# A change to a kernel

A Trainium2 kernel in Tile for eight cores. Each change is traced through the code before it is run; then its result is given, and at the end why.

## The inputs

From the reference program:

~~~python
D_MODEL = 1024
BATCH = 1
SEQ = 1024
DEPTH = 1
HEAD_DIM = 64
FOX_HEADS = D_MODEL // 2 // HEAD_DIM
RWKV_HEADS = D_MODEL // 2 // HEAD_DIM
FOX_WIDTH = FOX_HEADS * HEAD_DIM
RWKV_WIDTH = RWKV_HEADS * HEAD_DIM
D_MIX = FOX_WIDTH + RWKV_WIDTH
Q_BLOCK = 128
RMS_EPS = 1e-6
LNX_EPS = 64e-5
DECAY_LORA = max(32, int(round(1.8 * D_MODEL ** 0.5 / 32)) * 32)
ICLR_LORA = max(32, int(round(1.8 * D_MODEL ** 0.5 / 32)) * 32)
GATE_LORA = max(32, int(round(0.6 * D_MODEL ** 0.8 / 32)) * 32)
FOX_SPLITS = [FOX_WIDTH, FOX_WIDTH, FOX_WIDTH, FOX_WIDTH, FOX_HEADS, FOX_HEADS, FOX_HEADS]
RWKV_SPLITS = [RWKV_WIDTH, RWKV_WIDTH, RWKV_WIDTH, DECAY_LORA, ICLR_LORA, GATE_LORA]
FOX_COLS = sum(FOX_SPLITS)
RWKV_COLS = sum(RWKV_SPLITS)
D_IN_PROJ = FOX_COLS + RWKV_COLS
FORGET_BIAS_MEAN = 3.0
N_EXPERTS = 64
N_GROUPS = 8
TOPK_GROUPS = 4
TOP_K = 6
D_EXPERT = 256
D_SHARED = 256
ROUTED_SCALE = 2.5
EXPERT_BLOCK = 256
kernel_name = "hybrid_fox_rwkv7_moe_adaln"
~~~

The reference program's inputs, by name, type and shape, before any split over the cores:

~~~text
x: bfloat16 [1, 1024, 1024]
c: bfloat16 [1, 1024]
norm1_g: bfloat16 [1, 1024]
norm2_g: bfloat16 [1, 1024]
ada_w: bfloat16 [1, 1024, 6144]
ada_b: bfloat16 [1, 6144]
w_in: bfloat16 [1, 1024, 3896]
w_out: bfloat16 [1, 1024, 1024]
fox_qn_g: bfloat16 [1, 8, 64]
fox_kn_g: bfloat16 [1, 8, 64]
fox_on_g: bfloat16 [1, 8, 64]
fox_forget_b: bfloat16 [1, 8]
rw_mu: bfloat16 [1, 1824]
rw_w0: bfloat16 [1, 512]
rw_decay_up: bfloat16 [1, 64, 512]
rw_a0: bfloat16 [1, 512]
rw_iclr_up: bfloat16 [1, 64, 512]
rw_gate_up: bfloat16 [1, 160, 512]
rw_k_k: bfloat16 [1, 512]
rw_k_a: bfloat16 [1, 512]
rw_r_k: bfloat16 [1, 8, 64]
rw_lnx_g: bfloat16 [1, 512]
rw_lnx_b: bfloat16 [1, 512]
router_w: bfloat16 [1, 1024, 64]
router_bias: bfloat16 [1, 64]
exp_w_gate: bfloat16 [1, 64, 1024, 256]
exp_w_up: bfloat16 [1, 64, 1024, 256]
exp_w_down: bfloat16 [1, 64, 256, 1024]
sh_w_gate: bfloat16 [1, 1024, 256]
sh_w_up: bfloat16 [1, 1024, 256]
sh_w_down: bfloat16 [1, 256, 1024]
final_g: bfloat16 [1024]
~~~

## The kernel

This version passes the check below. Parts that the changes do not touch are left out, as marked.

~~~python
import numpy as np
import concourse.bass as bass
from concourse import mybir
from concourse.kernels.custom_comms.mesh import (
    tile_mesh_allgather_device,
    tile_mesh_alltoall_device,
    tile_mesh_reducescatter_device,
)
F32 = mybir.dt.float32
BF = mybir.dt.bfloat16
AF = mybir.ActivationFunctionType
OP = mybir.AluOpType
AX = mybir.AxisListType
R8 = ("core_a", "core_b", "hbm")
GROUPS = [list(range(8))]
DEC = float(np.exp(-0.5))
DUMPS = None
def input_shard_spec():
    vec = (None, R8)
    head = (None, R8, None)
    return {
        "ada_w": (None, None, R8),
# ... lines 23 to 38 left out
def kernel(tc, ins, outs):
    nc = tc.nc
    V, S, G, T, SY = nc.vector, nc.scalar, nc.gpsimd, nc.tensor, nc.sync
    pid = SY.partition_id()
    def dump(name, tile_ap, shape, dt=F32):
        if DUMPS is not None:
            d = nc.dram_tensor("dbg_" + name, list(shape), dt)
            SY.dma_start(out=d.ap() if hasattr(d, "ap") else d[:], in_=tile_ap)
            DUMPS["dbg_" + name] = 1
    def act(out, in_, func, bias=None, scale=None):
        kw = {}
        if bias is not None:
            kw["bias"] = bias
        if scale is not None:
            kw["scale"] = scale
        return S.activation(out=out, in_=in_, func=func, **kw)
    def tt(out, a, b, op, eng=None):
        return (eng or V).tensor_tensor(out=out, in0=a, in1=b, op=op)
    def stt(out, a, s, b, op0, op1):
        return V.scalar_tensor_tensor(out=out, in0=a, scalar=s, in1=b, op0=op0, op1=op1)
    def ts(out, a, s1, op0, s2=None, op1=None, eng=None):
        kw = {"op1": op1} if op1 is not None else {}
        return (eng or V).tensor_scalar(out=out, in0=a, scalar1=s1, scalar2=s2, op0=op0, **kw)
    eye = np.eye(128, dtype=np.float32)
    i_, j_ = np.meshgrid(np.arange(128), np.arange(128), indexing="ij")
# ... lines 64 to 69 left out
    for L in range(7):
        b = 1 << L
        m = ((i_ // (2 * b)) == (j_ // (2 * b))) & ((i_ // b) % 2 == 0) & ((j_ // b) % 2 == 1)
        lvl.append((m.T if L else m).astype(np.float32))
    iota = np.repeat(np.arange(128, dtype=np.float32)[None, :], 128, axis=0)
    tt0 = np.repeat(np.arange(128, dtype=np.float32)[:, None], 16, axis=1)
    r128 = np.repeat((128.0 * np.arange(8, dtype=np.float32))[None, :], 128, axis=0)
    cent = np.tile(np.eye(64, dtype=np.float32) - 1.0 / 64, (2, 1))
    cbf = np.concatenate([eye, ones_bd, mask_q, mask_k, incl, strict] + lvl + [iota, tt0, r128, cent], axis=1)
    w65 = np.zeros((128, 64), np.float32)
    w65[:64] = 1.0 / 64
# ... lines 81 to 91 left out
    misc[[32, 35], 6] = 1.0
    ar64 = np.repeat(np.arange(64, dtype=np.float32)[None, :], 128, axis=0)
    cf32 = np.concatenate([eye, w65, misc, selm_, ones_bd, incl, ar64], axis=1)
    from contextlib import ExitStack
    with ExitStack() as top:
        pool = lambda name, bufs=1, **k: top.enter_context(tc.tile_pool(name=name, bufs=bufs, **k))
        cst = pool("cst")
        pers = pool("pers")
        cb = cst.tile([128, cbf.shape[1]], BF, name="cb")
        cf = cst.tile([128, cf32.shape[1]], F32, name="cf")
        K = lambda n: cb[:, n * 128 : (n + 1) * 128]
        IDB, ONES, MQ, MK, INCL, STRICT = [K(n) for n in range(6)]
        LV = [K(6 + n) for n in range(7)]
        IOTA = K(13)
        TT0 = cb[:, 1792 : 1792 + 14]
        R128 = cb[:, 1808:1816]
        CENT = cb[:, 1816:1880]
        all1 = cst.tile([128, 128], BF, name="all1")
        G.memset(all1[:], 1.0)
        ALL1 = all1[:]
        IDF = cf[:, 0:128]
        W65 = cf[:65, 128:192]
        EPS6, EPSL, ONEF, TRASH, SCL, QSC = (cf[:, 192 + q : 193 + q] for q in range(6))
        SELF = cf[32:64, 200:328]
        FSEL = cf[32:64, 198:199]
        ONESF = cf[:, 328:456]
        INCLF = cf[:, 456:584]
        AR64 = cf[:, 584:648]
        late = pool("late")
        w_out = late.tile([128, 8, 1024], BF, name="w_out")
        mod = pers.tile([128, 48], F32, name="mod")
        gain2 = pers.tile([128, 8], F32, name="gain2")
        yT = pers.tile([128, 1024], BF, name="yT")
        NS = 3
        ep = pool("ep")
        h2d = nc.dram_tensor("h2d", [1024, 1024], BF)
        parts = [nc.dram_tensor("partd", [1152, 1024], BF)]
        x_own = ep.tile([128, 1024], BF, name="x_own")
        rwt = ep.tile([128, 8, 64], BF, name="rwt")
        rwf = ep.tile([128, 8, 64], F32, name="rwf")
        rsh = ep.tile([128, 64], F32, name="rsh")
        rbias = ep.tile([128, 64], BF, name="rbias")
        fing = ep.tile([128, 1024], BF, name="fing")
        g2bc = ep.tile([128, 1024], F32, name="g2bc")
        gbc = late.tile([128, 3072], F32, name="gbc")
        g1bc, gn2bc, sh2bc = (gbc[:, q * 1024 : (q + 1) * 1024] for q in range(3))
        with tc.tile_pool(name="ps1", bufs=4, space=bass.MemoryType.PSUM) as ps1, tc.tile_pool(name="pp", bufs=1) as pp:
            front(nc, tc, ins, pid, dict(locals()))
            dump("yT", yT[:], [128, 1024], BF)
        ps = pool("ps", bufs=2, space=bass.MemoryType.PSUM)
        def big(shape=(128, 1024), dt=F32, name="pbig"):
            return ps.tile(list(shape), dt, tag="big", name=name)
        def sml(shape=(128, 512), dt=F32, name="psml"):
            return ps.tile(list(shape), dt, tag="sml", bufs=4, name=name)
        SYNC = mybir.DependencyInfo(mybir.DependencyClass.Sync, mybir.DependencyReason.DATA)
        window = []
        def load_expert(bufs, ei, after=None, win=False):
            lo, hi, wd = bufs
            f = lambda n: ins[n][0, bass.ds(ei, 1)].rearrange("a r n -> (a r) n").rearrange("(k p) n -> p k n", p=128)
            q = []
            for o, n in ((0, "exp_w_gate"), (256, "exp_w_up")):
                if hi is None:
                    q.append((lo[:, :, o : o + 256], f(n)))
                else:
                    q.append((lo[:, :, o : o + 256], f(n)[:, 0:4, :]))
                    q.append((hi[:, :, o : o + 256], f(n)[:, 4:8, :]))
            q.append((wd, f("exp_w_down")))
            for o, s in q:
                d = SY.dma_start(out=o, in_=s)
                if after is not None:
                    tc.add_manual_dep(d.ins, after.ins.name, SYNC, reason="bulk load order")
                if win:
                    if len(window) >= 2:
                        tc.add_manual_dep(d.ins, window[-2].ins.name, SYNC, reason="bulk load window")
                    window.append(d)
            gu = (lambda k: lo[:, k, :]) if hi is None else (lambda k: (hi if k >= 4 else lo)[:, k % 4, :])
            return gu, wd
        def slots_e(q):
            t = [late.tile([128, 2048], BF, tag=f"EA{3 * q + s}", name="we") for s in range(3)]
            g = [t[s][:].rearrange("p (a n) -> p a n", a=4) for s in range(2)]
            return g[0], g[1], t[2][:].rearrange("p (a n) -> p a n", a=2)
        def slots_w():
            wgu = wxb.tile([128, 8, 512], BF, tag="wgu", name="wgu")
            wd = wxb.tile([128, 2, 1024], BF, tag="wd", name="wd")
            return wgu[:], None, wd[:]
        wts_e = {e: load_expert(slots_e(e), pid * 8 + e) for e in range(3)}
        yin = late.tile([128, 8, 128], BF, name="yin")
        tile_mesh_alltoall_device(tc, yin[:], yT[:].rearrange("p (s t) -> p s t", s=8), replica_groups=GROUPS)
        lp = pool("lp")
        wxb = pool("wxb", bufs=3)
        swg = lp.tile([128, 8, 512], BF, name="swg")
        swd = lp.tile([128, 2, 1024], BF, name="swd")
        px = [sml(name="px") for _ in range(2)]
        x1 = lp.tile([128, 1024], F32, name="x1")
        x1g = lp.tile([128, 1024], F32, name="x1g")
        x1T = lp.tile([128, 8, 128], F32, name="x1T")
        st = lp.tile([128, 8], F32, name="st")
        jk = lp.tile([128, 1024], BF, name="jk")
        H2 = [slice(0, 512), slice(512, 1024)]
        m0 = None
        pwm = ps.tile([128, 512], F32, tag="big", bufs=4, name="pwm")
        for _ in range(8):
            T.matmul(pwm[:, 0:512], lhsT=IDB, rhs=cb[:, 0:512], start=True, stop=True)
        for hf, h in enumerate(H2):
            for k in range(8):
                mm = T.matmul(px[hf][:], lhsT=yin[:, k, :], rhs=w_out[:, k, h], start=(k == 0), stop=(k == 7))
                m0 = m0 or mm
            if hf == 0:
                wts_e[5] = load_expert(slots_w(), pid * 8 + 5, after=m0)
                for o, n in ((swg[:, :, 0:256], "sh_w_gate"), (swg[:, :, 256:512], "sh_w_up"), (swd[:], "sh_w_down")):
                    d = SY.dma_start(out=o, in_=ins[n][0].rearrange("(k p) n -> p k n", p=128))
                    tc.add_manual_dep(d.ins, mm.ins.name, SYNC, reason="bulk load order")
            tt(x1[:, h], px[hf][:], g1bc[:, h], OP.mult)
            tt(x1[:, h], x1[:, h], x_own[:, h], OP.add)
            S.activation(out=jk[:, h], in_=x1[:, h], func=AF.Square, accum_out=st[:, hf : hf + 1])
            tt(x1g[:, h], x1[:, h], gn2bc[:, h], OP.mult, eng=G)
        dump("x1", x1[:], [128, 1024])
        tt(st[:, 0:1], st[:, 0:1], st[:, 1:2], OP.add)
        act(st[:, 1:2], st[:, 0:1], AF.Ln, bias=EPS6, scale=1.0 / 1024)
        act(st[:, 1:2], st[:, 1:2], AF.Exp, scale=-0.5)
        rstd = st[:, 1:2]
        h2tok = lp.tile([128, 1024], BF, name="h2tok")
        def h2ag(hf):
            tile_mesh_allgather_device(tc, h2d[:, H2[hf]], h2tok[:, H2[hf]], "R p f -> S (R p) f", replica_groups=GROUPS, stream=f"h2{hf}")
        ts(x1g[:, H2[0]], x1g[:, H2[0]], rstd, OP.mult, eng=G)
        tt(h2tok[:, H2[0]], x1g[:, H2[0]], sh2bc[:, H2[0]], OP.add, eng=G)
        h2ag(0)
        for hf in range(2):
            ph = sml([128, 4, 128], F32, "ph2")
            for q in range(4):
                T.transpose(ph[:, q, :], x1[:, (4 * hf + q) * 128 : (4 * hf + q + 1) * 128], IDF)
            (V.tensor_copy if hf else S.copy)(out=x1T[:, 4 * hf : 4 * hf + 4, :], in_=ph[:])
        pr = sml([128, 64], F32, "pr")
        for k in range(8):
            T.matmul(pr[:], lhsT=x1T[:, k, :], rhs=rwf[:, k, :], start=(k == 0), stop=(k == 7))
        sc = lp.tile([128, 64], F32, name="sc")
        stt(sc[:], pr[:], rstd, rsh[:], OP.mult, OP.add)
        lex = act(sc[:], sc[:], AF.Exp, scale=-1.0)
        for q in range(12):
            wm = T.matmul(pwm[:, 0:512], lhsT=IDB, rhs=cb[:, 0:512], start=True, stop=True)
            if q == 0:
                tc.add_manual_dep(wm.ins, lex.ins.name, SYNC, reason="keep the array clock up")
        pre2 = S.preload_act_table_set("silu_and_others")
        tc.add_manual_dep(pre2.ins, lex.ins.name, SYNC, reason="table order")
        ts(sc[:], sc[:], 1.0, OP.add)
        V.reciprocal(out=sc[:], in_=sc[:])
        sel = lp.tile([128, 64], F32, name="sel")
        tt(sel[:], sc[:], rbias[:], OP.add)
        t8 = lp.tile([128, 8, 8], F32, name="t8")
        for g in range(8):
            V.max(out=t8[:, g, :], in_=sel[:, g * 8 : g * 8 + 8])
        gsc = lp.tile([128, 8], F32, name="gsc")
        tt(gsc[:], t8[:, :, 0], t8[:, :, 1], OP.add)
        g8 = lp.tile([128, 8], F32, name="g8")
        V.max(out=g8[:], in_=gsc[:])
        gm = lp.tile([128, 8], F32, name="gm")
        ts(gm[:], gsc[:], g8[:, 3:4], OP.is_ge)
        ts(gm[:], gm[:], 1.0, OP.subtract, 1e30, OP.mult)
        selm = lp.tile([128, 64], F32, name="selm")
        tt(selm[:].rearrange("p (g e) -> p g e", g=8), sel[:].rearrange("p (g e) -> p g e", g=8), gm[:].unsqueeze(2).broadcast_to([128, 8, 8]), OP.add)
        e8 = lp.tile([128, 8], F32, name="e8")
        V.max(out=e8[:], in_=selm[:])
        em = lp.tile([128, 64], F32, name="em")
        wsum = lp.tile([128, 1], F32, name="wsum")
        stt(em[:], selm[:], e8[:, 5:6], sc[:], OP.is_ge, OP.mult)
        V.reduce_sum(out=wsum[:], in_=em[:], axis=AX.X)
        V.reciprocal(out=wsum[:], in_=wsum[:])
        wf = lp.tile([128, 64], F32, name="wf")
        wfi = ts(wf[:], em[:], wsum[:], OP.mult, 2.5, OP.mult)
        dump("wts", wf[:], [128, 64], F32)
        wall = lp.tile([128, 8, 64], F32, name="wall")
        tile_mesh_allgather_device(tc, wall[:], wf[:], "R p f -> S p R f", replica_groups=GROUPS, stream="wt")
        h2i = stt(h2tok[:, H2[1]], x1g[:, H2[1]], rstd, sh2bc[:, H2[1]], OP.mult, OP.add)
        tc.add_manual_dep(h2i.ins, wfi.ins.name, SYNC, reason="weights go first")
        h2ag(1)
        M = lp.tile([128, 8, 64], BF, name="M")
        RH = lp.tile([128, 8, 14, 5], BF, name="RH")
        G.memset(RH[:, :, :, 2], 1.0)
        G.tensor_copy(out=RH[:, :, :, 0], in_=TT0.unsqueeze(1).broadcast_to([128, 8, 14]))
        G.tensor_copy(out=RH[:, :, :, 1], in_=R128.unsqueeze(2).broadcast_to([128, 8, 14]))
        mi = ts(M[:], wall[:], 0.0, OP.is_gt)
        wq = late.tile([128, 8, 1024], BF, tag="w_out", name="wq")
        wts_e[3] = load_expert((wq[:, 0:4, :].rearrange("p a (b n) -> p (a b) n", b=2), None, wq[:, 4:6, :]), pid * 8 + 3, after=mi, win=True)
        wr4 = late.tile([128, 6, 1024], BF, tag="gbc", name="wr4")
        wts_e[4] = load_expert((wr4[:, 0:4, :].rearrange("p a (b n) -> p (a b) n", b=2), None, wr4[:, 4:6, :]), pid * 8 + 4, after=mi, win=True)
        h2b = lp.tile([128, 8, 128], BF, name="h2b")
        Mf = M[:].rearrange("p r e -> p (r e)")
        pP = sml([128, 512], F32, "pP")
        T.matmul(pP[:], lhsT=STRICT, rhs=Mf, start=True, stop=False)
        for s in range(1, 8):
            T.matmul(pP[:, s * 64 : 512], lhsT=ALL1, rhs=Mf[:, 0 : 512 - 64 * s], start=False, stop=(s == 7))
        pC = sml([128, 64], F32, "pC")
        for r in range(8):
            T.matmul(pC[:], lhsT=ALL1, rhs=M[:, r, :], start=(r == 0), stop=(r == 7))
        phb = sml([128, 8, 128], BF, "phb")
        for k in range(8):
            T.transpose(phb[:, k, :], h2tok[:, k * 128 : (k + 1) * 128], IDB)
        S.copy(out=h2b[:], in_=phb[:])
        pos1 = lp.tile([128, 8, 64], F32, name="pos1")
        stt(pos1[:].rearrange("p r e -> p (r e)"), pP[:], 1.0, Mf, OP.add, OP.mult)
        pidv = V.partition_id()
        posb = lp.tile([128, 8, 8], BF, name="posb")
        ts(posb[:], pos1[:, :, bass.ds(pidv * 8, 8)], -1.0, OP.add)
        wmy = lp.tile([128, 8, 8], F32, name="wmy")
        V.tensor_copy(out=wmy[:], in_=wall[:, :, bass.ds(pidv * 8, 8)])
        NX = 6
        NJ = 8 + NX
        V.tensor_copy(out=RH[:, :, 0:8, 3], in_=wmy[:])
        tt(RH[:, :, 0:8, 4], wmy[:], RH[:, :, 0:8, 3], OP.subtract)
        idxg = lp.tile([128, NJ], mybir.dt.int32, name="idxg")
        idxs = lp.tile([128, NJ], mybir.dt.int32, name="idxs")
        wsl = lp.tile([128, NJ], F32, name="wsl")
        def slots(js, lpp):
            n = len(js)
            pI = sml([128, n, 8], F32, "pI")
            for q, j in enumerate(js):
                oh = lpp.tile([128, 8, 128], BF, name="oh", bufs=2)
                pj = posb[:, :, j] if j < 8 else posxb[:, :, j - 8]
                tt(oh[:], pj.unsqueeze(2).broadcast_to([128, 8, 128]), IOTA.unsqueeze(1).broadcast_to([128, 8, 128]), OP.is_equal)
                for r in range(8):
                    T.matmul(pI[:, q, 0:5], lhsT=oh[:, r, :], rhs=RH[:, r, j, :], start=(r == 0), stop=(r == 7))
            I = lpp.tile([128, n, 8], F32, name="Icp", bufs=2)
            S.copy(out=I[:, :, 0:5], in_=pI[:, :, 0:5])
            a, b = js[0], js[-1] + 1
            tt(I[:, :, 5], I[:, :, 0], I[:, :, 1], OP.add, eng=G)
            G.tensor_copy(out=idxg[:, a:b], in_=I[:, :, 5])
            later.append((a, b, I))
        later = []
        def slots_rest():
            for a, b, I in later:
                ts(I[:, :, 6], I[:, :, 2], 1.0, OP.subtract, TRASH, OP.mult, eng=G)
                tt(I[:, :, 6], I[:, :, 5], I[:, :, 6], OP.add, eng=G)
                G.tensor_copy(out=idxs[:, a:b], in_=I[:, :, 6])
                tt(wsl[:, a:b], I[:, :, 3], I[:, :, 4], OP.add, eng=G)
            later.clear()
        hgs, gi = {}, {}
        def gather(j, lpp):
            hg = lpp.tile([128, 1024], BF, name="hg", bufs=7)
            gi[j] = G.indirect_dma_start(hg[:], None, h2d[:], bass.IndirectOffsetOnAxis(ap=idxg[:, j : j + 1], axis=0))
            hgs[j] = hg
        st_hT, st_ac = {}, {}
        def stA(j, lpp):
            hT = lpp.tile([128, 8, 128], BF, name="hTj", bufs=2)
            pt = sml([128, 8, 128], BF, "ptj")
            for k in range(8):
                T.transpose(pt[:, k, :], hgs[j][:, k * 128 : (k + 1) * 128], IDB)
            S.copy(out=hT[:], in_=pt[:])
            st_hT[j] = hT
        lsl = [None]
        def stB(j, w, lpp):
            pg = sml([128, 512], F32, "pgj")
            for k in range(8):
                T.matmul(pg[:], lhsT=st_hT[j][:, k, :], rhs=w[0](k), start=(k == 0), stop=(k == 7))
            sg = lpp.tile([128, 256], F32, name="sgj", bufs=2)
            lsl[0] = act(sg[:], pg[:, 0:256], AF.Silu)
            ac = lpp.tile([128, 256], BF, name="acj", bufs=2)
            stt(ac[:], sg[:], wsl[:, j : j + 1], pg[:, 256:512], OP.mult, OP.mult)
            st_ac[j] = ac
        def stC(j, w, lpp):
            ac = st_ac[j]
            pa = sml([128, 2, 128], BF, "paj")
            for f in range(2):
                T.transpose(pa[:, f, :], ac[:, f * 128 : (f + 1) * 128], IDB)
            aT = lpp.tile([128, 2, 128], BF, name="aTj", bufs=2)
            V.tensor_copy(out=aT[:], in_=pa[:])
            py = [ps.tile([128, 512], F32, tag="big", bufs=4, name="pyj") for _ in range(2)]
            for hf in range(2):
                for f in range(2):
                    T.matmul(py[hf][:], lhsT=aT[:, f, :], rhs=w[1][:, f, hf * 512 : hf * 512 + 512], start=(f == 0), stop=(f == 1))
            ysb = lpp.tile([128, 1024], BF, name="ysb", bufs=4)
            for hf, h in enumerate(H2):
                tt(ysb[:, h], py[hf][:], g2bc[:, h], OP.mult)
            G.indirect_dma_start(parts[0][:], bass.IndirectOffsetOnAxis(ap=idxs[:, j : j + 1], axis=0), ysb[:], None, compute_op=OP.add)
        def slot_gather(js):
            slots(js, lp)
            for j in js:
                gather(j, lp)
            slots_rest()
        slot_gather([0])
        slot_gather([1, 2])
        cnt = lp.tile([128, 64], F32, name="cnt")
        V.tensor_copy(out=cnt[:], in_=pC[:])
        def xslots(i, lpp):
            ev = V.value_load(xei[0:1, i : i + 1], min_val=0, max_val=63)
            ts(posxb[:, :, i], pos1[:, :, bass.ds(ev, 1)].rearrange("p r e -> p (r e)"), xe[:, 1, i : i + 1], OP.subtract)
            wx = wall[:, :, bass.ds(ev, 1)].rearrange("p r e -> p (r e)")
            V.tensor_copy(out=RH[:, :, 8 + i, 3], in_=wx)
            tt(RH[:, :, 8 + i, 4], wx, RH[:, :, 8 + i, 3], OP.subtract)
        def xload(i, bufs):
            ev = SY.value_load(xei[0:1, i : i + 1], min_val=0, max_val=63)
            return load_expert(bufs, ev, win=i < NS)
        sact = lp.tile([128, 2, 128], BF, name="sact")
        for f in range(2):
            pg_ = sml([128, 256], F32, "psg")
            for gu in range(2):
                for k in range(8):
                    T.matmul(pg_[:, gu * 128 : gu * 128 + 128], lhsT=swg[:, k, gu * 256 + f * 128 : gu * 256 + f * 128 + 128], rhs=h2b[:, k, :], start=(k == 0), stop=(k == 7))
            sg = lp.tile([128, 128], F32, name="sg", bufs=2)
            act(sg[:], pg_[:, 0:128], AF.Silu)
            tt(sact[:, f, :], sg[:], pg_[:, 128:256], OP.mult)
        psh = [ps.tile([128, 512], F32, tag="big", bufs=4, name="psh") for _ in range(2)]
        for hf in range(2):
            for f in range(2):
                T.matmul(psh[hf][:], lhsT=sact[:, f, :], rhs=swd[:, f, hf * 512 : hf * 512 + 512], start=(f == 0), stop=(f == 1))
        shx = lp.tile([128, 1024], F32, tag="x1g", name="shx")
        for hf, h in enumerate(H2):
            S.copy(out=shx[:, h], in_=psh[hf][:])
        xhl = lp.tile([128, 2, 1024], BF, tag="x1T", name="xhl")
        slot_gather([3, 4])
        slot_gather([5, 6, 7])
        for e in (6, 7):
            wts_e[e] = load_expert(slots_w(), pid * 8 + e, win=True)
        stA(0, lp)
        stB(0, wts_e[0], lp)
        stA(1, lp)
        xb = lp.tile([128, 64], F32, name="xb")
        ts(xb[:], cnt[:], 128.0, OP.is_gt)
        for k in range(2, 8):
            stt(xb[:], cnt[:], 128.0 * k, xb[:], OP.is_gt, OP.add)
        one64 = lp.tile([128, 64], F32, name="one64")
        V.memset(one64[:], 1.0)
        XI = lp.tile([128, 64], F32, name="XI")
        V.tensor_tensor_scan(out=XI[:], data0=one64[:], data1=xb[:], initial=0.0, op0=OP.mult, op1=OP.add)
        XO = lp.tile([128, 64], F32, name="XO")
        tt(XO[:], XI[:], xb[:], OP.subtract)
        jv = lp.tile([128, NX], F32, name="jv")
        V.tensor_copy(out=jv[:], in_=AR64.rearrange("p (i c) -> p i c", c=8)[:, 0:NX, bass.ds(pidv, 1)].rearrange("p i c -> p (i c)"))
        sx = lp.tile([128, NS, 64], F32, name="sx")
        xt = lp.tile([128, NS, 64], F32, name="xt")
        xe = lp.tile([128, 2, NX], F32, name="xe")
        xei = lp.tile([128, NX], mybir.dt.int32, name="xei")
        def select(a):
            q = slice(a, a + NS)
            full = [128, NS, 64]
            jvb = jv[:, q].unsqueeze(2).broadcast_to(full)
            tt(sx[:], XO[:].unsqueeze(1).broadcast_to(full), jvb, OP.is_le)
            tt(xt[:], XI[:].unsqueeze(1).broadcast_to(full), jvb, OP.is_gt)
            tt(sx[:], sx[:], xt[:], OP.mult)
            tt(xt[:], sx[:], AR64.unsqueeze(1).broadcast_to(full), OP.mult)
            V.reduce_sum(out=xe[:, 0, q], in_=xt[:], axis=AX.X)
            V.tensor_copy(out=xei[:, q], in_=xe[:, 0, q])
            tt(xt[:], sx[:], XO[:].unsqueeze(1).broadcast_to(full), OP.mult)
            V.reduce_sum(out=xe[:, 1, q], in_=xt[:], axis=AX.X)
            tt(xe[:, 1, q], jv[:, q], xe[:, 1, q], OP.subtract)
            ts(xe[:, 1, q], xe[:, 1, q], 128.0, OP.mult, 129.0, OP.add)
        select(0)
        nxf = lp.tile([128, 1], F32, name="nxf")
        nxi = lp.tile([128, 1], mybir.dt.int32, name="nxi")
        ts(nxf[:], XI[:, 63:64], jv[:, NS : NS + 1], OP.is_gt)
        V.tensor_copy(out=nxi[:], in_=nxf[:])
        posxb = lp.tile([128, 8, NX], BF, name="posxb")
        allw = dict(wts_e)
        nj = 8 + NS
        for j in range(1, nj + 1):
            if j + 1 < nj:
                stA(j + 1, lp)
            if j < nj:
                stB(j, allw[j], lp)
            stC(j - 1, allw[j - 1], lp)
            if j - 1 < NS:
                allw[7 + j] = xload(j - 1, slots_e(j - 1))
            if j == 2:
                for i in range(NS):
                    xslots(i, lp)
            if 3 <= j < 3 + NS:
                slot_gather([8 + j - 3])
            if j == 6:
                shi = tt(shx[:], shx[:], g2bc[:], OP.mult)
                tc.add_manual_dep(shi.ins, lsl[0].ins.name, SYNC, reason="late")
                tt(x1[:], x1[:], shx[:], OP.add)
                G.tensor_copy(out=xhl[:, 0, :], in_=x1[:])
                tt(xhl[:, 1, :], x1[:], xhl[:, 0, :], OP.subtract)
        nxr = nc.values_load(nxi[0:1, 0:1], min_val=0, max_val=1)
        with tc.If(nxr > 0):
            select(NS)
            for i in range(NS, NX):
                xslots(i, lp)
            slots([8 + i for i in range(NS, NX)], lp)
            slots_rest()
            for i in range(NS, NX):
                gather(8 + i, lp)
                w = xload(i, slots_w())
                stA(8 + i, lp)
                stB(8 + i, w, lp)
                stC(8 + i, w, lp)
        pre3 = S.preload_act_table_set("natural_log_exp_and_others")
        tc.add_manual_dep(pre3.ins, lsl[0].ins.name, SYNC, reason="table order")
        pacc = [ps.tile([128, 512], F32, tag="big", bufs=4, name="pacc") for _ in range(2)]
        for hf, h in enumerate(H2):
            for q in range(2):
                T.matmul(pacc[hf][:], lhsT=IDB, rhs=xhl[:, q, h], start=(q == 0), stop=False)
        for hf, h in enumerate(H2):
            rv = late.tile([128, 8, 512], BF, tag=("w_out", "gbc")[hf], name="rv")
            tile_mesh_alltoall_device(tc, rv[:], parts[0][0:1024, h], "R (S p) f -> S p R f", replica_groups=GROUPS, stream=f"p{hf}")
            for r in range(8):
                T.matmul(pacc[hf][:], lhsT=IDB, rhs=rv[:, r, :], start=False, stop=(r == 7))
            S.activation(out=jk[:, h], in_=pacc[hf][:], func=AF.Square, accum_out=st[:, 2 + hf : 3 + hf])
        tt(st[:, 2:3], st[:, 2:3], st[:, 3:4], OP.add)
        act(st[:, 4:5], st[:, 2:3], AF.Ln, bias=EPS6, scale=1.0 / 1024)
        act(st[:, 4:5], st[:, 4:5], AF.Exp, scale=-0.5)
        fin = lp.tile([128, 1024], BF, name="fin")
        oview = outs[0][0].rearrange("(r p) d -> p r d", p=128)
        for hf, h in enumerate(H2):
            stt(fin[:, h], pacc[hf][:], st[:, 4:5], fing[:, h], OP.mult, OP.mult)
            fall = wxb.tile([128, 8, 512], BF, tag="wgu", name="fall")
            tile_mesh_allgather_device(tc, fall[:], fin[:, h], "R p f -> S p R f", replica_groups=GROUPS, stream=f"fin{hf}")
            SY.dma_start(out=oview[:, :, h], in_=fall[:])
def front(nc, tc, ins, pid, C):
    V, S, G, T, SY = nc.vector, nc.scalar, nc.gpsimd, nc.tensor, nc.sync
    act, tt, stt, ts = C["act"], C["tt"], C["stt"], C["ts"]
    pp, ps1, late, mod, gain2, yT = C["pp"], C["ps1"], C["late"], C["mod"], C["gain2"], C["yT"]
    IDB, IDF, ONES, ONESF, ONEF, EPS6, EPSL = (C[k] for k in ("IDB", "IDF", "ONES", "ONESF", "ONEF", "EPS6", "EPSL"))
    LV, SCL, QSC, W65, SELF = C["LV"], C["SCL"], C["QSC"], C["W65"], C["SELF"]
    LO, UP = slice(0, 64), slice(64, 128)
    HF = [slice(0, 512), slice(512, 1024)]
    EA = {t: q for q, t in enumerate(("rbc", "z6", "eD", "sak", "f7", "z1", "z0", "z5", "z2"))}
    def tile(shape, dt, name, tag=None, bufs=None):
        tag = tag or name
        if tag in EA:
            return late.tile(list(shape), dt, name=name, tag=f"EA{EA[tag]}")
        return pp.tile(list(shape), dt, name=name, tag=tag, **({"bufs": bufs} if bufs else {}))
    def bank(tag, shape=(128, 512), dt=F32, name="pb"):
        return ps1.tile(list(shape), dt, tag=tag, name=name + tag)
    TBL = "natural_log_exp_and_others"
    S.preload_act_table_set(TBL)
    c_sb = tile([8, 128], BF, "c_sb")
    SY.dma_start(out=c_sb[:], in_=ins["c"][0].rearrange("(k p) -> k p", p=128))
    x_own = C["x_own"]
    SY.dma_start(out=x_own[:], in_=ins["x"][0, bass.ds(pid * 128, 128), :])
    ada = [tile([128, 2, 768], BF, f"ada{k}", f"a{k}") for k in range(4)]
    adar = ins["ada_w"][0].rearrange("(k p) n -> p k n", p=128)
    G.dma_start(out=C["cb"][:], in_=nc.inline_tensor(C["cbf"], name="cbf")[:])
    S.dma_start(out=C["cf"][:], in_=nc.inline_tensor(C["cf32"], name="cf32")[:])
    for k in range(4):
        SY.dma_start(out=ada[k][:], in_=adar[:, 2 * k : 2 * k + 2, :])
    rows = tile([32, 128], BF, "rows")
    G.memset(rows[:], 0.0)
# ... lines 529 to 531 left out
    S.dma_start(out=adab[0:6, :], in_=ins["ada_b"][0].rearrange("(k p) -> k p", p=128))
    S.dma_start(out=ng[0:8, :], in_=ins["norm1_g"][0].rearrange("(k p) -> k p", p=128))
    S.dma_start(out=ng[8:16, :], in_=ins["norm2_g"][0].rearrange("(k p) -> k p", p=128))
    ORD = (3, 6, 5, 1, 2, 0)
# ... lines 536 to 539 left out
    RB = 2072
    hs = lambda base: wr[:, :, bass.ds(pid * 64 + base, 64)]
    def wl(t, off, src):
        SY.dma_start(out=w_raw[t][:, :, off : off + src.shape[-1]], in_=src)
    wl(3, 0, hs(1536))
    wl(3, 64, wr[:, :, RB + 1536 : RB + 1600])
    wl(6, 0, wr[:, :, RB + 1792 : RB + 1824])
    wl(6, 64, wr[:, :, RB + 1600 : RB + 1664])
    for q in range(3):
        SY.dma_start(out=wtmp[:, :, q : q + 1], in_=wr[:, :, bass.ds(pid + 2048 + 8 * q, 1)])
    v1 = lambda n: ins[n][0:1, :]
    v3 = lambda n: ins[n][0, 0:1, :]
    for r_, off, src in ((1, 64, v1("rw_a0")), (2, 64, v1("rw_k_k")), (3, 64, v1("rw_k_a")), (4, 64, v3("rw_r_k")), (5, 64, v1("rw_lnx_g")), (6, 64, v1("rw_lnx_b")), (12, 0, v3("fox_qn_g")), (12, 64, v3("fox_kn_g")), (2, 0, v3("fox_on_g"))):
        SY.dma_start(out=rows[r_ : r_ + 1, off : off + src.shape[-1]], in_=src)
    wl(1, 0, hs(1024))
    wl(1, 64, hs(RB + 512))
# ... lines 556 to 560 left out
    def prow(r, off, src):
        G.dma_start(out=rows[r : r + 1, off : off + src.shape[-1]], in_=src)
    ss = tile([128, 2], F32, "ss")
    junk = tile([128, 1024], BF, "junk", "gd01")
    S.activation(out=junk[:], in_=x_own[:], func=AF.Square, accum_out=ss[:, 0:1])
# ... lines 566 to 569 left out
    for k in range(8):
        T.transpose(pth[:, k, :], x_own[:, k * 128 : (k + 1) * 128], IDB)
    xs = tile([128, 8, 128], BF, "xs")
    V.tensor_copy(out=xs[:], in_=pth[:])
    xT = tile([128, 8, 1024], BF, "xT")
    tile_mesh_allgather_device(tc, xT[:], xs[:].rearrange("p k t -> p (k t)"), "R p f -> S p R f", replica_groups=GROUPS, stream="xT")
    pt = bank("A", [128, 8], BF)
    T.transpose(pt[:], c_sb[:], IDB[0:8, 0:8])
    cc = tile([128, 8], F32, "cc")
    V.tensor_copy(out=cc[:], in_=pt[:])
    ce = tile([128, 8], F32, "ce")
    act(ce[:], cc[:], AF.Exp, scale=-1.0)
    ts(ce[:], ce[:], 1.0, OP.add)
    V.reciprocal(out=ce[:], in_=ce[:])
    tt(ce[:], ce[:], cc[:], OP.mult)
    csb = tile([128, 8, 2], BF, "csb")
    V.tensor_copy(out=csb[:, :, 0], in_=ce[:])
    tt(csb[:, :, 1], ce[:], csb[:, :, 0], OP.subtract)
    mrow = tile([2, 768], F32, "mrow", "z0")
    pmr0, pmr1 = bank("A", [2, 512]), bank("A", [2, 256])
# ... lines 590 to 592 left out
    S.copy(out=mrow[:, 0:512], in_=pmr0[:])
    V.tensor_copy(out=mrow[:, 512:768], in_=pmr1[:])
    pt2 = bank("A", [128, 64], BF)
    T.transpose(pt2[:, 0:8], adab[:], IDB[0:8, 0:8])
    T.transpose(pt2[:, 16:32], ng[:], IDB[0:16, 0:16])
    adabc = tile([128, 24], F32, "adabc")
    V.tensor_copy(out=adabc[:, 0:8], in_=pt2[:, 0:8])
# ... lines 600 to 606 left out
    V.memset(mymod[:, 7:8], 0.0)
    tile_mesh_allgather_device(tc, modg[:], mymod[:], "R p f -> S p R f", replica_groups=GROUPS, stream="mod")
    V.tensor_copy(out=mod[:].rearrange("p (a b) -> p a b", a=8), in_=modg[:, :, 0:6])
    gain1 = tile([128, 8], F32, "gain1")
    stt(gain1[:], mod[:, 8:16], 1.0, ngc[:, 0:8], OP.add, OP.mult)
    pidg = G.partition_id()
    mu = ins["rw_mu"]
    prow(7, 64, mu[0:1, bass.ds(pidg * 64 + 512, 64)])
    prow(8, 0, mu[0:1, bass.ds(pidg * 64 + 1024, 64)])
    prow(8, 64, mu[0:1, bass.ds(pidg * 64, 64)])
    prow(9, 64, mu[0:1, 1536:1600])
    prow(10, 0, mu[0:1, 1664:1792])
# ... lines 619 to 622 left out
    S.dma_start(out=lora[64:128, 0, :], in_=ins["rw_decay_up"][0])
    S.dma_start(out=lora[64:128, 1, :], in_=ins["rw_iclr_up"][0])
    S.dma_start(out=lora[0:128, 2, :], in_=ins["rw_gate_up"][0, 0:128, :])
    S.dma_start(out=lora[0:32, 3, :], in_=ins["rw_gate_up"][0, 128:160, :])
    fbb = tile([128, 1], BF, "fbb")
    S.dma_start(out=fbb[:], in_=ins["fox_forget_b"][0:1, :].broadcast_to([128, 1]))
    pt3 = bank("B", [128, 32], BF)
    T.transpose(pt3[:], rows[:], IDB[0:32, 0:32])
    pcol = tile([128, 16], F32, "pcol")
    V.tensor_copy(out=pcol[:], in_=pt3[:, 0:16])
# ... lines 633 to 637 left out
    def fold(t):
        if t in (1, 2, 0, 5):
            G.tensor_tensor(out=w_sc[t][:], in0=w_raw[t][:], in1=gain1[:].unsqueeze(2).broadcast_to([128, 8, 128]), op=OP.mult)
            return
        for k in range(8):
            ts(w_sc[t][:, k, :], w_raw[t][:, k, :], gain1[:, k : k + 1], OP.mult)
    G.memset(w_raw[6][:, :, 32:64], 0.0)
    for q in range(3):
        G.tensor_copy(out=w_raw[6][:, :, 32 + q : 33 + q], in_=wtmp[:, :, q : q + 1])
# ... lines 647 to 652 left out
    tt(wt32[:], wtmp[:, :, 0:3], gain1[:].unsqueeze(2).broadcast_to([128, 8, 3]), OP.mult)
    tt(w_sc[6][:, :, 35:38], wt32[:], w_sc[6][:, :, 32:35], OP.subtract)
    for h in range(2):
        prb = bank("B")
        for c in range(4):
            T.matmul(prb[:, c * 128 : (c + 1) * 128], lhsT=modg[:, 4 * h + c, 6:7].broadcast_to([128, 128]), rhs=IDF, start=True, stop=True)
        S.copy(out=rbc[:, HF[h]], in_=prb[:])
    sh2c = tile([128, 8, 2], BF, "sh2c")
    V.tensor_copy(out=sh2c[:, :, 0], in_=mod[:, 0:8])
    tt(sh2c[:, :, 1], mod[:, 0:8], sh2c[:, :, 0], OP.subtract)
    zb = tile([128, 7, 2], F32, "zb")
    nmb = tile([128, 7], F32, "nmb")
    MUI = {1: 7, 2: 8, 3: 9, 5: 10, 6: 11}
    z = {t: tile([128, 1024], F32, f"z{t}") for t in ORD}
    def zproj(t):
# ... lines 668 to 673 left out
        P = tile([128, 1024], F32, f"P{t}", "P", bufs=2)
# ... lines 675 to 677 left out
        for h in range(2):
# ... lines 679 to 682 left out
            if t == 5:
                tc.add_manual_dep(pi_.ins, env["l1e"].ins.name, SYNC, reason="order")
            if t in MUI:
                zi_ = act(z[t][:, HF[h]], P[:, HF[h]], AF.Identity, scale=omu[:, MUI[t] : MUI[t] + 1], bias=zbt)
                if t == 5:
                    tc.add_manual_dep(zi_.ins, env["l1x"].ins.name, SYNC, reason="order")
            else:
                act(z[t][:, HF[h]], P[:, HF[h]], AF.Identity, bias=zbt)
        if t in MUI:
            stt(nmb[:, t : t + 1], m_, -1.0, zbt, OP.mult, OP.mult)
            tt(z[t][:, 0:1], z[t][:, 0:1], nmb[:, t : t + 1], OP.add)
            if t == 2:
                stt(z[t][:, 1:512], P[:, 0:511], m_, z[t][:, 1:512], OP.mult, OP.add)
                stt(z[t][:, 512:1024], P[:, 511:1023], m_, z[t][:, 512:1024], OP.mult, OP.add)
                return
            stt(z[t][:, 1:1024], P[:, 0:1023], m_, z[t][:, 1:1024], OP.mult, OP.add)
    zproj(3)
# ... lines 700 to 724 left out
    SYNC = mybir.DependencyInfo(mybir.DependencyClass.Sync, mybir.DependencyReason.DATA)
    pre = S.preload_act_table_set(TBL)
    tc.add_manual_dep(pre.ins, lsig.ins.name, SYNC, reason="table order")
# ... lines 728 to 732 left out
    fold(5)
    SY.dma_start(out=C["rwt"][:], in_=ins["router_w"][0].rearrange("(k p) n -> p k n", p=128))
    rwf = C["rwf"]
    S.copy(out=rwf[:], in_=C["rwt"][:])
    rk, rr, rv = z[1][UP, :], z[2][UP, :], z[2][LO, :]
    gd01 = tile([128, 1024], BF, "gd01")
    env = dict(locals())
# ... lines 740 to 742 left out
    wlo = tile([128, 8, 128], BF, "wlo")
    tt(wlo[:], w32[:], w_sc[0][:], OP.subtract)
    next(ra)
    zproj(0)
# ... lines 747 to 757 left out
    def hold(d):
        tc.add_manual_dep(d.ins, lsig.ins.name, SYNC, reason="bulk load order")
    V.tensor_copy(out=C["rsh"][:], in_=prb[:])
    wo = ins["w_out"][0]
    w_out = C["w_out"]
    hold(SY.dma_start(out=w_out[0:64], in_=wo[0:512, :].rearrange("(k p) n -> p k n", p=64)))
    hold(SY.dma_start(out=w_out[64:128], in_=wo[512:1024, :].rearrange("(k p) n -> p k n", p=64)))
    mg = tile([128, 32], F32, "mg")
    V.tensor_copy(out=mg[:, 0:8], in_=mod[:, 16:24])
# ... lines 767 to 769 left out
    pmg = bank("B", [32, 128])
    T.transpose(pmg[:], mg[:], IDF)
    mgr = tile([32, 128], F32, "mgr")
    V.tensor_copy(out=mgr[:], in_=pmg[:])
    mgd = nc.dram_tensor("mgd", [32, 128], F32)
    hold(SY.dma_start(out=mgd[:], in_=mgr[:]))
    mgv = mgd[:].rearrange("a b -> (a b)").unsqueeze(0).broadcast_to([128, 4096])
    SY.dma_start(out=C["gbc"][:], in_=mgv[:, 0:3072])
    SY.dma_start(out=C["g2bc"][:], in_=mgv[:, 3072:4096])
    hold(SY.dma_start(out=C["rbias"][:], in_=ins["router_bias"][0:1, :].broadcast_to([128, 64])))
    hold(SY.dma_start(out=C["fing"][:], in_=ins["final_g"][:].unsqueeze(0).broadcast_to([128, 1024])))
    for part in C["parts"]:
        hold(SY.dma_start(out=part[:].rearrange("(a p) f -> p a f", p=128), in_=zt[:].unsqueeze(1).broadcast_to([128, 9, 1024])))
    U = tile([128, 8, 1024], BF, "U", "xT")
# ... lines 784 to 798 left out
def fox(E):
    nc, C = E["nc"], E["C"]
    V, S, G, T = nc.vector, nc.scalar, nc.gpsimd, nc.tensor
    act, tt, stt, ts, tile, bank = (E[k] for k in ("act", "tt", "stt", "ts", "tile", "bank"))
    z, sak, pcol, gcol, yT, sgf, fbb = (E[k] for k in ("z", "sak", "pcol", "gcol", "yT", "sgf", "fbb"))
    IDB, ONESF, ONEF, EPS6, W65 = (C[k] for k in ("IDB", "ONESF", "ONEF", "EPS6", "W65"))
    LO, UP, HF = E["LO"], E["UP"], E["HF"]
# ... lines 806 to 809 left out
    G.tensor_scalar(out=dm[LO, 0:1], in0=z[1][LO, 0:1], scalar1=-1.0, scalar2=None, op0=OP.mult)
# ... lines 811 to 813 left out
    G.tensor_scalar(out=dm[UP, 0:1], in0=qk[UP, 0:1], scalar1=-1.0, scalar2=None, op0=OP.mult)
# ... lines 815 to 824 left out
    E["tc"].add_manual_dep(fwi.ins, E["env"]["bti"].ins.name, E["SYNC"], reason="order")
# ... lines 826 to 843 left out
    U = E["U"]
    QB, KB, QH, KH = (U[:, q, :] for q in range(4))
# ... lines 846 to 851 left out
        S.copy(out=KB[64:68, HF[h]], in_=pc[64:68, :])
# ... lines 853 to 856 left out
    E["tc"].add_manual_dep(sqi.ins, E["env"]["l1x"].ins.name, E["SYNC"], reason="order")
# ... lines 858 to 863 left out
        G.tensor_copy(out=QH[LO, h], in_=qk[LO, h])
        G.tensor_copy(out=KH[UP, h], in_=qk[UP, h])
        tt(QH[UP, h], qk[LO, h], QH[LO, h], OP.subtract)
        tt(KB[LO, h], qk[UP, h], KH[UP, h], OP.subtract)
        G.tensor_copy(out=KH[LO, h], in_=KH[UP, h])
        G.tensor_copy(out=QB[LO, h], in_=QH[LO, h])
        yield
    w65b = tile([128, 64], BF, "w65b")
    G.tensor_copy(out=w65b[0:65, :], in_=W65)
# ... lines 873 to 877 left out
    S.copy(out=va[:, :, 0:64], in_=pv[:])
# ... lines 879 to 902 left out
        S.copy(out=QB[64:68, HF[g]], in_=pmx[64:68, :])
        po = bank("A", [65, 512])
        nk = 4 * (g + 1)
        def pv_mm(i, q0, w, pb):
            T.matmul(po[:, q0 - g * 512 : 512], lhsT=va[:, i, :], rhs=pb[:, 0:w], start=(i == 0), stop=(i == nk - 1))
# ... lines 908 to 933 left out
def rwkv(E):
    nc, C = E["nc"], E["C"]
    V, S, G, T = nc.vector, nc.scalar, nc.gpsimd, nc.tensor
    act, tt, stt, ts, tile, bank = (E[k] for k in ("act", "tt", "stt", "ts", "tile", "bank"))
    z, pcol, yT, sw, aa, lora, oka = (E[k] for k in ("z", "pcol", "yT", "sw", "aa", "lora", "oka"))
    rk, rr, rv, gd01, gd2 = (E[k] for k in ("rk", "rr", "rv", "gd01", "gd2"))
    IDB, ONES, EPSL, LV = (C[k] for k in ("IDB", "ONES", "EPSL", "LV"))
    LO, UP, HF = E["LO"], E["UP"], E["HF"]
    IDU = IDB[UP, 64:128]
# ... lines 943 to 974 left out
    RA = tile([128, 8, 2, 128], BF, "RA", "f6")
    KT = tile([128, 8, 128], BF, "KT")
    BT = tile([128, 8, 128], BF, "BT")
    tt(KT[UP].rearrange("p c t -> p (c t)"), kmod[UP, :], eI[UP, :], OP.mult)
    c4 = lambda ap: ap.rearrange("p (c t) -> p c t", c=4)
    def rab(b):
        h, cs = HF[b], slice(4 * b, 4 * b + 4)
        stt(kkn[UP, h], rk[:, h], pcol[UP, 2:3], kkn[UP, h], OP.mult, OP.mult)
        stt(RA[UP, cs, 1, :], c4(kkn[UP, h]), -1.0, eD[UP, cs, 0:128], OP.mult, OP.mult)
        tt(aa[UP, h], aa[UP, h], kkn[UP, h], OP.mult)
        tt(RA[UP, cs, 0, :], c4(rr[:, h]), eD[UP, cs, 1:129], OP.mult)
        E["bti"] = tt(BT[UP, cs].rearrange("p c t -> p (c t)"), aa[UP, h], eI[UP, h], OP.mult)
    rab(0)
    rvb = sqk[LO, :]
    G.tensor_copy(out=rvb, in_=rv)
# ... lines 990 to 993 left out
    G.tensor_copy(out=msk[:, 0, :], in_=C["INCL"])
    G.tensor_copy(out=msk[:, 1, :], in_=C["STRICT"])
    mskb = msk[:].rearrange("p a t -> p (a t)").unsqueeze(1).broadcast_to([128, 2, 256])
    bc = lambda ap, n: ap.unsqueeze(1).broadcast_to([128, n, 128])
    def gram(dst, lt, c2):
        pgm = bank("B", [128, 2, 2, 128])
        for q in range(2):
            c = 2 * c2 + q
            T.matmul(pgm[:, q], lhsT=lt[UP, c, :], rhs=RA[UP, c], start=True, stop=True)
        E["gi"] = tt(dst[:, 2 * c2 : 2 * c2 + 2].rearrange("p c a t -> p c (a t)"), pgm[:].rearrange("p c a t -> p c (a t)"), mskb, OP.mult)
    XS = {"a": ("w3", "w5"), "c": ("w6", "v3"), "b": ("v6", "v5"), "d": ("v1", "w1")}
    X = [tile([128, 4, 128], BF, f"X0{b}", XS["a"][b]) for b in range(2)]
    XT = [tile([128, 4, 128], BF, f"XT0{b}", XS["c"][b]) for b in range(2)]
# ... lines 1007 to 1023 left out
    def tok(dst, src, idn):
        ptk = bank("B", [128, 8, 64], BF)
        for c in range(8):
            T.transpose(ptk[:, c, :], src(c), idn)
        S.copy(out=dst, in_=ptk[:])
# ... lines 1029 to 1065 left out
    for L in range(1, 7):
        Xn = [tile([128, 4, 128], BF, f"X{L}{b}", XS["ab"[L % 2]][b]) for b in range(2)]
        XTn = [tile([128, 4, 128], BF, f"XT{L}{b}", XS["cd"[L % 2]][b]) for b in range(2)]
        E_ = []
# ... lines 1070 to 1093 left out
        X, XT = Xn, XTn
        E.setdefault("l1x", xc_)
        yield
    WU = E["U"][:, 4, :].rearrange("p (c t) -> p c t", c=8)
# ... lines 1098 to 1101 left out
        (V.tensor_copy if b else S.copy)(out=WU[:, 4 * b : 4 * b + 4], in_=pwu[:])
    side(6)
    ZT = tile([128, 8, 64], F32, "ZT", "v0")
    QF = tile([128, 8, 64], F32, "QF", "w0")
# ... lines 1106 to 1114 left out
    XX = tile([128, 8, 128], BF, "XXr", "f5")
    def xxr(b):
        pxr = bank("B", [128, 4, 128])
        for q in range(4):
            c = 4 * b + q
            T.matmul(pxr[UP, q, :], lhsT=WU[:, c, 0:64], rhs=MBm[:, c, 0, :], start=True, stop=True)
        tt(XX[UP, 4 * b : 4 * b + 4], pxr[UP], RA[UP, 4 * b : 4 * b + 4, 0, :], OP.add)
# ... lines 1122 to 1129 left out
    def out1(p):
        a, n = pieces[p]
        cs_ = slice(a * 128, (a + n) * 128)
        py = bank("A", [128, n, 128])
        for q in range(n):
            d = a + q
            T.matmul(py[UP, q, :], lhsT=tokV[:, d, :], rhs=MKm[:, d, 0, :], start=True, stop=False)
            T.matmul(py[UP, q, :], lhsT=WU[:, d, 64:128], rhs=MBm[:, d, 0, :], start=False, stop=False)
            T.matmul(py[UP, q, :], lhsT=sb_[UP, d, :], rhs=XX[UP, d, :], start=False, stop=True)
        S.copy(out=yb[UP, cs_], in_=py[UP].rearrange("p a b -> p (a b)"))
    def out2(p):
        a, n = pieces[p]
        cs_ = slice(a * 128, (a + n) * 128)
        pyc = bank("B", [128, 256])
        T.matmul(pyc[UP, :], lhsT=C["CENT"][UP, :], rhs=yb[UP, cs_], start=True, stop=True)
        act(sqk[UP, cs_], pyc[UP, :], AF.Square)
        stt(yr[UP, cs_], pyc[UP, :], pcol[UP, 5:6], gg[UP, cs_], OP.mult, OP.mult)
    def out3(p):
        a, n = pieces[p]
        cs_ = slice(a * 128, (a + n) * 128)
        pvr = bank("A", [128, 256])
        T.matmul(pvr[UP, :], lhsT=ONES[UP, 64:128], rhs=sqk[UP, cs_], start=True, stop=True)
        eV = tile([128, 512], F32, "eV", "xs" if p % 2 else "w1")
        act(eV[UP, 0:256], pvr[UP, :], AF.Ln, bias=EPSL[UP, :], scale=1.0 / 64)
        act(eV[UP, 0:256], eV[UP, 0:256], AF.Exp, scale=-0.5)
        tt(yr[UP, cs_], yr[UP, cs_], eV[UP, 0:256], OP.mult)
        tt(yT[UP, cs_], yr[UP, cs_], bon[UP, cs_], OP.add)
# ... lines 1157 to 1160 left out
        G.tensor_copy(out=sb_[UP, c, :], in_=st_[c][UP, :])
# ... lines 1162 to 1178 left out
~~~

## The check

Each version is built for the chip and then run in the instruction-level simulator with its race detector on. The run must end, and the outputs must be finite and agree with the reference within bounds. A version can fail by a data race, a semaphore race, a deadlock, NaN or inf, wrong values, a read of memory that it has not written, or a refusal by the build. The simulator fills memory that was never written with NaN and refuses most reads of bytes that still belong to an earlier tile. Tile gives a tile its slot at its first write; tiles of one tag take their slots in the order in which the code first writes them, while other ready work may be reordered; a deadlock over slots is found when the kernel is built. The race detector takes semaphore waits and drains, with what follows from them, as order. Queue order serves between TensorE's matmuls and transposes, except in the row-tile case below; on another engine it does not order a compute instruction's write after an earlier compute instruction's read, whatever the distance. It also counts as data races, when nothing orders them, two engines on one PSUM bank and 32-partition quadrant, reads included; two matmuls from different row tiles of one tiling mode into one bank and quadrant; and two Pool instructions in which different Q7 cores both read or both write the same 16 partitions, the cores being counted from each operand's start partition. A wait on an engine's compute instruction covers its earlier compute instructions. Most reads of SBUF or PSUM bytes last written under another tensor's name are refused, padding included.

## Change 1, to the kernel above

~~~diff
--- before.py
+++ after.py
@@ -1,5 +1,6 @@
 import numpy as np
 import concourse.bass as bass
+from concourse.replica_groups import PhysicalAddress, get_dma_mask_from_physical, logical_to_physical_core_id
 from concourse import mybir
 from concourse.kernels.custom_comms.mesh import (
     tile_mesh_allgather_device,
@@ -491,11 +492,21 @@
         act(st[:, 4:5], st[:, 4:5], AF.Exp, scale=-0.5)
         fin = lp.tile([128, 1024], BF, name="fin")
         oview = outs[0][0].rearrange("(r p) d -> p r d", p=128)
+        fall = [wxb.tile([128, 8, 512], BF, tag="wgu", name="fall") for _ in range(2)]
         for hf, h in enumerate(H2):
             stt(fin[:, h], pacc[hf][:], st[:, 4:5], fing[:, h], OP.mult, OP.mult)
-            fall = wxb.tile([128, 8, 512], BF, tag="wgu", name="fall")
-            tile_mesh_allgather_device(tc, fall[:], fin[:, h], "R p f -> S p R f", replica_groups=GROUPS, stream=f"fin{hf}")
-            SY.dma_start(out=oview[:, :, h], in_=fall[:])
+        with tc.collective(replica_groups=GROUPS, shared_outs=[fall[0][:], fall[1][:]], sems=2, stream="fin") as cc:
+            for arm in tc.SwitchCoreId([mybir.EngineType.Pool], n=256):
+                rank = arm.logical % 8
+                phys = [logical_to_physical_core_id(arm.logical - rank + r, arm.node_id_4) for r in range(8)]
+                to = PhysicalAddress.from_phys(phys[0], node_id=arm.node_id_4)
+                for hf, h in enumerate(H2):
+                    cc.remote_dma(fall[hf][:, rank, :], fin[:, h], remote_sem=cc.sems[hf], pid=to.pnc, routing_id=to.rid, dma_engine_mask=get_dma_mask_from_physical(int(arm) % 128, phys[0]))
+                if rank == 0:
+                    for hf in range(2):
+                        cc.wait_inc(cc.sems[hf], sum(bin(get_dma_mask_from_physical(p, phys[0])).count("1") for p in phys), acquire=[fall[hf][:]])
+        for hf, h in enumerate(H2):
+            SY.dma_start(out=oview[:, :, h], in_=fall[hf][:])
 def front(nc, tc, ins, pid, C):
     V, S, G, T, SY = nc.vector, nc.scalar, nc.gpsimd, nc.tensor, nc.sync
     act, tt, stt, ts = C["act"], C["tt"], C["stt"], C["ts"]
~~~

### Trace

1. Hunk by hunk.
 - Import hunk: adds `PhysicalAddress`, `get_dma_mask_from_physical`, `logical_to_physical_core_id`. No memory is touched.
 - Tail hunk, allocation: `fall` becomes a list of two `[128, 8, 512]` BF tiles of tag "wgu" in `wxb` (bufs=3), made before the loop.
 - Tail hunk, loop: both `stt` into `fin` are kept; the two `tile_mesh_allgather_device` calls (streams fin0, fin1) are removed.
 - Tail hunk, collective: one `tc.collective` with `shared_outs` of both tiles and `sems=2`, an arm per core on Pool, two `remote_dma` per arm, and two `wait_inc` only under `rank == 0`.
 - Tail hunk, stores: two `SY.dma_start` into `oview[:, :, h]` on every core, from `fall[hf]`.

2. Space and slots. Is there room for two `fall` tiles at once? One takes 8 * 512 * 2 = 8192 bytes per partition, the same as `wgu` from `slots_w()`. The tag has three slots and two tiles are live, so nothing grows. Earlier holders in code order are experts 5, 6 and 7, then three tiles inside `tc.If(nxr > 0)`. The last use of a weight tile is a matmul in `stB`, which precedes the tail, so two slots can be released. No slot cycle appears: `fall[1]` does not need `fall[0]`'s slot. This closes.

3. `fin`. Does the send read a finished `fin`? `stt(fin[:, h], pacc[hf][:], st[:, 4:5], fing[:, h], ...)` writes columns 0..511 for hf=0 and 512..1023 for hf=1. `cc.remote_dma(fall[hf][:, rank, :], fin[:, h], ...)` reads the same columns under the same name, an ordinary tile dependency of the Pool instruction on Vector. Shapes are [128, 512] on both sides. The `stt` has one PSUM input, `pacc`, and SBUF operands otherwise, which the Trainium skill's PSUM page allows for VectorE. Unchanged and closed.

4. Who is the target? In each arm, `rank = arm.logical % 8`, and `phys` lists the eight physical cores of the group starting at `arm.logical - rank`. The target is `PhysicalAddress.from_phys(phys[0], ...)`: index 0, with no loop over r. First trip, logical 0: rank 0, sends its halves to itself at `fall[0][:, 0, :]` and `fall[1][:, 0, :]`. Middle trip, logical 3: rank 3, sends into core 0's `fall[hf][:, 3, :]`. Last trip, logical 7: rank 7, sends into core 0's `fall[hf][:, 7, :]`. In total 16 remote writes, all landing on rank 0. Core 0's two tiles are covered: 8 rows of 512 columns each, no overlap.

5. Semaphore counts on core 0. Could the wait pass early or never? Each sender p uses the mask `get_dma_mask_from_physical(int(arm) % 128, phys[0])` and raises `cc.sems[hf]`; the wait sums the bit counts of `get_dma_mask_from_physical(p, phys[0])` over the eight p. With `int(arm) % 128` being the sender's physical id, each term matches one sender's mask, and each half has its own semaphore. What one remote DMA adds per engine, the Trainium skill does not say for this call; the sum has the form of one per engine, and one per participating engine is what the skill's DMA page gives for a completion count. No mismatch is shown.

6. Cross-core overwrite on core 0. May rank 5 write `fall[0]` on core 0 while core 0 still uses that slot as `wgu`? The tiles are declared as `shared_outs` of the collective, and a Tile collective carries ready signals for which peers wait. Nothing printed shows the signal being skipped. No fault is established here.

7. Ranks 1 to 7. Who writes `fall` there? The removed `tile_mesh_allgather_device(tc, fall[:], fin[:, h], "R p f -> S p R f", ...)` filled `fall` on every core with all eight rows. Now, with the target fixed at `phys[0]`, the list of step 4 has no write to core 1's `fall[0]` or `fall[1]`: not from a peer, and not core 1's own row, since its `remote_dma` destination resolves on core 0. No memset or copy names `fall` elsewhere.

8. Do those ranks read it? `for hf, h in enumerate(H2): SY.dma_start(out=oview[:, :, h], in_=fall[hf][:])` stands outside both the `with` and the arms, so every core runs it. On core 1 the source is 8192 bytes per partition in 128 partitions, under the name `fall`, with no byte of it written. The removed wait also left nothing for cores 1..7: `wait_inc` sits under `rank == 0`, so their stores need no arrival at all.

9. What do those bytes hold? The tag's three slots were filled by `load_expert(slots_w(), ...)` for experts 5, 6 and 7, each writing `lo[:, :, 0:256]` and `lo[:, :, 256:512]`, the full 8 x 512. If the overflow block runs, it refills slots with other `wgu` weights. Either way the bytes were last written under another tile's name. Could `shared_outs` alone count as a write? It names the tile as output for dependencies and slot allocation; in the run, bytes are written only by DMAs, and none arrives on core 1. So the store on ranks 1..7 reads an earlier tile's bytes, which the check refuses. Timing does not matter: no later write exists either.

10. Is the store perhaps harmless because only core 0's output counts? The read itself is refused in the simulator before any comparison; were it let through, cores 1..7 would write expert weights to their outputs and the values would differ.

11. The rest. The two stores on SY write disjoint column halves. `pacc` banks are read only by Vector here, after the Square activations that feed `st[:, 4:5]`. Lines left out elsewhere (such as `input_shard_spec`) do not write `fall`.

12. Weighing. Core 0 appears sound: rows, counts and acquire agree. On cores 1..7 the store of `fall` is a certain read of bytes belonging to earlier `wgu` tiles, on every schedule. Wrong values on those cores would be the later form of the same fault; a hang or a count mismatch is only possible. The forecast is a refused stale read. The remaining doubt is whether the builder's collective accounts for `shared_outs` as written on cores that receive nothing and whether only the first core's output is compared.

Verdict before the run: it reads memory that it has not written, or goes out of bounds (chance of passing: 14 in 100).

### Result

The version read memory that it had not written, or went out of bounds.

~~~text
concourse.bass_interp.WorkerFailure: Worker process crashed during simulation: 2 (exit code 1), 3 (exit code 1), 4 (exit code 1), 5 (exit code 1), 6 (exit code 1), 7 (exit code 1), 8 (exit code 1)
Worker 2 raised RuntimeError: Attempt to read data for sbuf tensor fall_2966 (id: 377) accessed memory that's potentially conflicting with
- wgu_1610 (line 175, id: 205)
(The other workers' errors are in this exception's `raised`, and on stderr.)
~~~

## Trying a fix

Steps 7 to 9 found this fault. Worker 2 is the first of seven failing workers (2 to 8); it reads `fall_2966` (id 377) over `wgu_1610` (line 175, id 205). Each core stores `fall`, but `phys[0]` and `rank == 0` deny cores 1 to 7 the eight rows and an arrival count of their own.

~~~diff
--- before.py
+++ after.py
@@ -500,10 +500,10 @@
                 rank = arm.logical % 8
                 phys = [logical_to_physical_core_id(arm.logical - rank + r, arm.node_id_4) for r in range(8)]
-                to = PhysicalAddress.from_phys(phys[0], node_id=arm.node_id_4)
                 for hf, h in enumerate(H2):
-                    cc.remote_dma(fall[hf][:, rank, :], fin[:, h], remote_sem=cc.sems[hf], pid=to.pnc, routing_id=to.rid, dma_engine_mask=get_dma_mask_from_physical(int(arm) % 128, phys[0]))
-                if rank == 0:
-                    for hf in range(2):
-                        cc.wait_inc(cc.sems[hf], sum(bin(get_dma_mask_from_physical(p, phys[0])).count("1") for p in phys), acquire=[fall[hf][:]])
+                    for dst in phys:
+                        to = PhysicalAddress.from_phys(dst, node_id=arm.node_id_4)
+                        cc.remote_dma(fall[hf][:, rank, :], fin[:, h], remote_sem=cc.sems[hf], pid=to.pnc, routing_id=to.rid, dma_engine_mask=get_dma_mask_from_physical(int(arm) % 128, dst))
+                for hf in range(2):
+                    cc.wait_inc(cc.sems[hf], sum(bin(get_dma_mask_from_physical(p, phys[rank])).count("1") for p in phys), acquire=[fall[hf][:]])
         for hf, h in enumerate(H2):
             SY.dma_start(out=oview[:, :, h], in_=fall[hf][:])
~~~

Every core now receives eight rows in each half, and each arm announces the sum of the masks aimed at its own core, so the unchanged stores wait for written bytes. The sends per arm grow from 2 to 16, while buffers and semaphores stay the same. The remaining risks are a count that differs from the mask bits on some route, a limit on sends in one collective, and a fault that the crash hid. Chance of passing: 73 in 100.

The patched version passed the check.

The pass confirms that writing all eight rows on every core, with a count in each arm, removes the refused read (not run on a chip). The patch cures the fault. It keeps the single collective and its two semaphores but gives up the send to one core: 128 remote writes over the group instead of 16. No run tested the targets and the counts apart, so neither part of the patch is proven alone.

## Why change 1 failed

The rule that decides is the check's: most reads of bytes last written under another tensor's name are refused, this store's among them, and `shared_outs` writes none. In the original kernel `tile_mesh_allgather_device` wrote `fall` on every core before that core's store.

On a chip (not run) the failing version would store leftover bytes from ranks 1 to 7 and leave rank 0's gather intact; the refusal itself is the checker's.

The trace in hindsight. Steps 7 to 9 decided it and hold in their finding that no send reaches ranks 1 to 7. Step 8's "left nothing for cores 1..7" is false: a dependent after the join waits for the largest count over the arms, and the join pads the others up to it; that wait brings no data. Step 5's one increment per engine was a guess; the pass of the patched version, which uses the same sum for every receiver, agrees with it. The result settles step 12's doubt about `shared_outs`: it does not count as a write. Step 11 spoke of left-out lines.

To carry over. When an all-gather becomes a send to one core, check every later read of the destination on the other cores: naming a tile in `shared_outs` writes no bytes there. Each core that is to read the gathered rows from the tile needs the data sent to it and a wait for its own arrivals.
